# A change to a kernel

A Trainium2 kernel in raw Bass. Each change is traced through the code before it is run; then its result is given, and at the end why.

## The inputs

From the reference program:

~~~python
D_MODEL = 1024
BATCH = 1
SEQ = 256
DEPTH = 2
N_MIXERS = 4
D_FF = 2816
N_MOD = 9
EPS = 1e-6
Q_BLOCK = 128
GRID_W = 64
POOL_WINDOWS = (2, 4, 8, 16)
N_POOL = len(POOL_WINDOWS)
POOL_GROUP = D_MODEL // N_POOL
DIFF_HEADS = 8
DIFF_HEAD_DIM = D_MODEL // DIFF_HEADS // 2
DIFF_V_DIM = 2 * DIFF_HEAD_DIM
ROPE_THETA = 500000.0
ROT_DIM = DIFF_HEAD_DIM // 4
GQA_HEADS = 8
GQA_KV_HEADS = 2
GQA_HEAD_DIM = D_MODEL // GQA_HEADS
GQA_GROUP = GQA_HEADS // GQA_KV_HEADS
GQA_Q_DIM = GQA_HEADS * GQA_HEAD_DIM
GQA_KV_DIM = GQA_KV_HEADS * GQA_HEAD_DIM
AXIAL_THETA = 10000.0
AXIAL_DIM = GQA_HEAD_DIM // 2
CONV_WIDTH = 3
DEPTH_2 = 1
A_HEADS = 8
A_HEAD_DIM = 64
A_WIDTH = A_HEADS * A_HEAD_DIM
MOBA_BLOCK = 256
MOBA_TOPK = 3
MOBA_QCHUNK = 32
ROPE_THETA_2 = 10000.0
B_HEADS = 4
B_HEAD_DIM = 128
B_WIDTH = B_HEADS * B_HEAD_DIM
MLSTM_CHUNK = 64
CONV_WIDTH_2 = 4
D_FF_2 = ((8 * D_MODEL + 3 * 256 - 1) // (3 * 256)) * 256
NORM_EPS = 1e-6
IN_WIDTH = sum(IN_SIZES)
def setup_inputs(seed=0):
    out = dict(first_inputs(seed))
    for name, value in second_inputs(seed + 1).items():
        if name != "x":
            out[name + "_2"] = value
    return out
def setup_inputs(seed=0):
    import zlib
    import numpy as np
    out = dict(_drawn_inputs(seed))
    spreads = {}
    factors = {'norm_mix_g_2': 5.071,
     'b_igate_2': 200.0,
     'mlstm_norm_g_2': 23.625,
     'norm_ffn_g_2': 11.063,
     'norm_final_g_2': 21.585}
    for name, (base, spread) in spreads.items():
        noise = np.random.default_rng([zlib.crc32(name.encode()), seed]).standard_normal(out[name].shape)
        drawn = base * np.exp(spread * noise) if base else spread * noise
        out[name] = __import__('jax').numpy.asarray(drawn.astype(out[name].dtype))
    for name, factor in factors.items():
        out[name] = (out[name] * factor).astype(out[name].dtype)
    return out
~~~

## The kernel

This version passes the check below. Parts that the changes do not touch are left out, as marked.

~~~python
import math
from collections import namedtuple
from contextlib import ExitStack
import numpy as np
import concourse.bass as bass
from concourse import mybir
F32 = mybir.dt.float32
F32R = mybir.dt.float32r
ALU = mybir.AluOpType
ACT = mybir.ActivationFunctionType
AX = mybir.AxisListType
P = 128
D = 1024
S = 256
TB = S // P
KT = D // P
FF = 2816
EPS = 1e-6
PIECE = 2048
# ... lines 20 to 22 left out
RAW = 3
RING = 6
NMOD = 9
MCH = 512
A, B, T, M = 4, 5, 6, 7
# ... lines 28 to 36 left out
class Nth:
    def __init__(self, first, i=None, per=0):
        self.first, self.i, self.per = first, i, per
        self.at = first if i is None else i * per + first
    def back(self, k):
        return self.first - k if self.i is None else self.i * self.per + (self.first - k)
    def lap(self, size):
# ... lines 44 to 48 left out
    def next(self, name):
        n = self.n.get(name, 0)
        self.n[name] = n + 1
        if self.i is None:
            return Nth(n)
        return Nth(n, self.i, self.per[name])
    def seen(self, name):
        n = self.n.get(name, 0)
        return n if self.i is None else self.i * self.per[name] + n
# ... lines 58 to 98 left out
def build(nc, d, out):
# ... lines 100 to 102 left out
    def sem(name):
        return ctx.enter_context(nc.semaphore(name))
    with ctx:
        ps = ctx.enter_context(nc.psum_tensor("ps", [P, 8, BLK], F32))
        raw = sb("raw", RAW * PIECE)
        whi = sb("whi", RING * PIECE, F32R)
        wlo = sb("wlo", RING * PIECE, F32R)
# ... lines 110 to 112 left out
        xn = sb("xn", TB * D)
# ... lines 114 to 116 left out
        arena = sb("arena", 9984)
# ... lines 118 to 122 left out
        scol = sb("scol", KT)
        cact = sb("cact", KT)
        ss = sb("ss", 2)
        rstd = sb("rstd", 2)
# ... lines 127 to 130 left out
        xnt = xn[:, :].rearrange("p (t n) -> p t n", t=TB)
# ... lines 132 to 135 left out
        C_NORM, C_C, C_MIX, C_FFN, C_CONV = 0, 48, 56, 64, 72
        NROWS = 104
        def norm_col(layer, j):
            at = C_NORM + (3 * layer + j) * KT
            return cols[:, at:at + KT]
        def mod_cols(layer, v):
            at = (layer * NMOD + v) * KT
            return modc[:, at:at + KT]
        class Arena:
            def __init__(self):
                self.at = 0
            def take(self, n, parts=P):
                self.at += n
                assert self.at <= 9984, self.at
                return arena[0:parts, self.at - n:self.at]
# ... lines 151 to 158 stand in the diff
        row = arena[:, 9984 - D:9984]
        ar = Arena()
        ar.at = 4 * MCH * 2 + MCH + TB * FFW
        padded = ar.take(2 * (S + 16)).rearrange("p (k s) -> p k s", k=2)
        win = [ar.take(2 * (S + 16)).rearrange("p (k s) -> p k s", k=2) for _ in range(2)]
# ... lines 164 to 185 left out
        ar.at = rest
        qTa, kTa = rdiag[:, :], ar.take(S)
        pa2 = [ar.take(384) for _ in range(2)]
        paT = ar.take(384)
        ar.at = rest
# ... lines 191 to 195 left out
        qkc = xn[:, :].rearrange("p (k s) -> p k s", k=KT)
        diag = xn[:, 0:D].rearrange("p (k n) -> p k n", k=KT)
# ... lines 198 to 204 left out
        raw_landed = [sem(f"raw_landed{i}") for i in range(RAW)]
        w_hi, w_lo, w_used = sem("w_hi"), sem("w_lo"), sem("w_used")
        filled = {b: sem(f"filled{b}") for b in (A, B, T, M)}
        xt_done, xn_dve, xn_act = sem("xt_done"), sem("xn_dve"), sem("xn_act")
        drained = {b: sem(f"drained{b}") for b in (A, B, T, M)}
        sums_done = sem("sums_done")
        sums_read = [sem("sums_read0"), sem("sums_read1")]
        silu_done = sem("silu_done")
# ... lines 213 to 219 stand in the diff
        gate_used = sem("gate_used")
        x_ready, x_step, sq_done, rstd_v, rstd_done = sem("x_ready"), sem("x_step"), sem("sq_done"), sem("rstd_v"), sem("rstd_done")
        rdiag_ready, hf_ready, nt_hi, nt_lo = sem("rdiag_ready"), sem("hf_ready"), sem("nt_hi"), sem("nt_lo")
        x_landed, prm_landed, ident_landed = sem("x_landed"), sem("prm_landed"), sem("ident_landed")
        cols_copied = sem("cols_copied")
        row_landed, edge_landed, attn_landed, mix_landed, late_landed = (
            sem("row_landed"), sem("edge_landed"), sem("attn_landed"), sem("mix_landed"), sem("late_landed"))
        consts_set, cact_ready = sem("consts_set"), sem("cact_ready")
        out_done, y_ready = sem("out_done"), sem("y_ready")
        dve_chain, pool_chain, act_chain = sem("dve_chain"), sem("pool_chain"), sem("act_chain")
        pool_diff, pool_hi, pool_lo = sem("pool_diff"), sem("pool_hi"), sem("pool_lo")
        lam_prod, lam_exp = sem("lam_prod"), sem("lam_exp")
        roped = sem("roped")
        top_ready, probs_ready, mix_ready, head_out, out_copied = (
            sem("top_ready"), sem("probs_ready"), sem("mix_ready"), sem("head_out"), sem("out_copied"))
        heads_v, heads_rstd, heads_normed = sem("heads_v"), sem("heads_rstd"), sem("heads_normed")
        conv_in, conv_sum, conv_out, conv_done = sem("conv_in"), sem("conv_sum"), sem("conv_out"), sem("conv_done")
        gated, ob_scaled, gab_read, gab_ready = sem("gated"), sem("ob_scaled"), sem("gab_read"), sem("gab_ready")
        mask_landed, attention_over = sem("mask_landed"), sem("attention_over")
        rows_step, rows_act, rows_done = sem("rows_step"), sem("rows_act"), sem("rows_done")
        hb_ready, den_abs = sem("hb_ready"), sem("den_abs")
        den_ready, decay_in, decay_out = sem("den_ready"), sem("decay_in"), sem("decay_out")
        y_done, merged = sem("y_done"), sem("merged")
        def kn(w, k0, k, c0, n):
            return w.rearrange("(k p) n -> p k n", p=P)[:, k0:k0 + k, c0:c0 + n]
        ffns = [(d["ffn_w_gu"][0, 0], d["ffn_w_down"][0, 0]), (d["ffn_w_gu"][0, 1], d["ffn_w_down"][0, 1]),
# ... lines 246 to 256 stand in the diff
        in_blocks = [0, 512, 1024, 1536, 2048, 2560, 3072, 3592, 4104, 4616, 5128]
        def pieces_of_matrix(w, blocks, kt=KT):
            return [(kn(w, k0, 4, c0, BLK), 4) for c0 in blocks for k0 in range(0, kt, 4)]
        pool_pieces = [(d["pool_w"].rearrange("g (k p) n -> p (g k) n", p=P), 8)]
# ... lines 261 to 266 left out
        def slot(buf, n, size):
            s = n.first % size
            return buf[:, s * PIECE:(s + 1) * PIECE]
# ... lines 270 to 281 left out
        def _(sp):
            n = Tally()
            def free_slot(p):
                if p.i is not None or p.first >= RAW:
                    sp.wait_ge(w_hi, p.back(RAW - 2))
# ... lines 287 to 296 stand in the diff
                dst, landed = free_slot(n.next("piece"))
                dst = dst.rearrange("p (k n) -> p k n", k=2)
                src = w.rearrange("(j k p) n -> p k j n", p=P, k=2)
                for k in range(2):
                    sp.dma_start(dst[:, k, :], src[:, k, bass.ds(j, 1), :].rearrange("p j n -> p (j n)"))\
# ... lines 302 to 309 stand in the diff
                        load_gu(gu, i * 2 + (e + 1), 0)
                        load_gu(gu, i * 2 + (e + 1), 4)
                        load_down(down, i * 2 + e)
                    n.leave((STEPS - 1) // 2)
                load_down(down, STEPS - 1)
            def matrix(pieces):
                for src, k in pieces:
                    dst, landed = free_slot(n.next("piece"))
                    dst = dst.rearrange("p (k n) -> p k n", k=k)
                    for h in range(2):
# ... lines 320 to 325 stand in the diff
            sp.dma_start(prow[64:72, :], d["norm_ffn_g_2"].rearrange("a (k p) -> (a k) p", p=P)).then_inc(prm_landed, 16)
            sp.dma_start(prow[72:104, :], d["conv_w_2"].rearrange("a j (k p) -> (a j k) p", p=P)).then_inc(prm_landed, 16)
# ... lines 328 to 334 stand in the diff
            ffn(2)
            matrix(qkv_pieces)
            matrix(wo_pieces)
# ... lines 338 to 343 left out
            for t in range(TB):
                sp.wait_ge(y_ready, t + 1)
                sp.dma_start(out[0, t * P:(t + 1) * P, :], xnt[:, t, :]).then_inc(out_done, 16)
            sp.wait_ge(out_done, 16 * TB)
        @block.tensor
        def _(pe):
            n = Tally()
            def piece():
# ... lines 352 to 354 left out
                return whi[:, s * PIECE:(s + 1) * PIECE], wlo[:, s * PIECE:(s + 1) * PIECE]
# ... lines 356 to 366 left out
            def columns(kt, first):
                o = [None, None]
                for h in range(kt // 4):
# ... lines 370 to 372 left out
                    for t in range(TB):
                        if h == 0:
                            o[t] = bank((A, B)[t])
                        if first is not None:
# ... lines 377 to 443 left out
            def sum_chunk():
                c = n.next("chunk")
                pe.wait_ge(acc_step, c.at * KT + KT)
                o = bank(M)
# ... lines 448 to 463 stand in the diff
                mm.then_inc(filled[M], 1)
            def gate_rows(banks=(M, T)):
                g = n.next("gate")
                pe.wait_ge(diag_ready, g.at + 1)
                for h, b in enumerate(banks):
                    pe.matmul(bank(b), ones[:, :], xn[:, h * BLK:(h + 1) * BLK], start=True, stop=True)\
                      .then_inc(filled[b], 1)
            def turn_join(blocks=(0, 1)):
                for t in blocks:
                    j = n.next("join")
# ... lines 474 to 479 left out
            def turn_half(src, t, h):
                b = ((A, B), (T, M))[t][h]
                o = bank(b)
                for q in range(4):
                    mm = pe.transpose(o[:, q * P:(q + 1) * P], src[:, t, (4 * h + q) * P:(4 * h + q + 1) * P], ident[:, :])
                mm.then_inc(filled[b], 1)
            def ffn_head(f):
# ... lines 487 to 521 left out
                if MOD_HEAD[f]:
                    sum_chunk()
            def ffn_steps(f):
                def step(par, chunk):
# ... lines 526 to 529 left out
                    if chunk:
                        sum_chunk()
                step(0, MOD_SECOND[f])
                c = 2 if MOD_LOOP[f] else 0
                with pe.Fori(0, TURNS[f]) as i:
                    n.enter(i, {"piece": 6, A: 2, B: 2, T: 2, **({M: c, "chunk": c} if c else {})})
                    for e in range(2):
                        step(1 - e, MOD_LOOP[f])
                    n.leave(TURNS[f])
            def ffn(f, gated):
# ... lines 540 to 556 left out
                if MOD_LAST[f]:
                    sum_chunk()
                if gated:
# ... lines 560 to 575 left out
            def first_ffn():
# ... lines 577 to 579 left out
                d10 = down_piece()
                pe.wait_ge(drained[T], n.seen(T))
                down_block(d10, 0, 0, False, True).then_inc(sums_done, 1)
                down_block(d10, 0, 1, False, True).then_inc(w_used, 1)
# ... lines 584 to 590 stand in the diff
                wl = wl.rearrange("p (k n) -> p k n", k=KT)
                s = n.next("sums").at
                for t in range(TB):
                    sums_free(t, s)
# ... lines 595 to 632 left out
            def diff_attention():
                first = n.next("turned").at
                first_blocks(first)
                for _ in range(4):
# ... lines 637 to 640 left out
                def turn_qk(h):
                    o = bank(T)
                    for i, c0 in enumerate((0, D)):
# ... lines 644 to 647 left out
                def scores(h):
                    pe.wait_ge(drained[T], n.seen(T))
                    for c, b in enumerate((A, B)):
# ... lines 651 to 689 left out
            def second_mix():
# ... lines 691 to 766 left out
                pe.wait_ge(gated, 1)
# ... lines 768 to 776 left out
                for g, src in enumerate((va_rows[3], va_rows[1])):
                    for t in range(TB):
                        mm = pe.transpose(o[:, (2 * g + t) * 4:(2 * g + t) * 4 + 4], src[:, t * P:(t + 1) * P],
# ... lines 780 to 818 left out
            def for_b(first):
# ... lines 820 to 822 left out
                for t in range(TB):
                    o = bank((A, B)[t])
                    turned(t, 1, first)
                    for k in range(4):
                        mm = three(o, nth[:, 4 + k, t * P:(t + 1) * P], ntl[:, 4 + k, t * P:(t + 1) * P],
                                   wh[:, k, :], wl[:, k, :], k == 0, k == 3)
                    if t == 0:
# ... lines 830 to 835 stand in the diff
            pe.transpose(o[:, 0:NROWS], prow[0:NROWS, :], ident[0:NROWS, 0:NROWS])
# ... lines 837 to 847 stand in the diff
            turn_join((0,))
            ffn(1, True)
            ffn(2, True)
# ... lines 851 to 855 left out
        def _(act):
            n = Tally()
            own = Chain(act, act_chain)
            def make_hi():
                p = n.next("piece")
                act.wait_ge(raw_landed[p.first % RAW], p.lap(RAW) * 32 + 32)
                if p.i is not None or p.first >= RING:
                    act.wait_ge(w_used, p.back(RING - 2))
                s, r = p.first % RING, p.first % RAW
                nc.scalar.activation(whi[:, s * PIECE:(s + 1) * PIECE], raw[:, r * PIECE:(r + 1) * PIECE],
                                     ACT.Copy).then_inc(w_hi, 1)
            def split(k):
                for _ in range(k):
                    make_hi()
# ... lines 870 to 902 left out
            def gate_rows(scale, banks=(M, T)):
# ... lines 904 to 906 left out
                for h, b in enumerate(banks):
# ... lines 908 to 910 left out
            def squares(t):
                q = n.next("squares")
                act.wait_ge(x_ready, q.at + 1)
                junk = ps[:, 2 * t:2 * t + 2, :].rearrange("p b n -> p (b n)")
                nc.scalar.activation(junk, x[:, t, :], ACT.Square, accum_out=ss[:, t:t + 1]).then_inc(sq_done, 1)
            def second_half(t, j, g_cols, shift):
                act.wait_ge(xt_done, 4 * j + 2 * t + 2)
                if t == 0:
                    act.wait_ge(g_ready, j + 1)
                for q in range(4):
                    k = 4 + q
                    e = nc.scalar.activation(xnt[:, t, k * P:(k + 1) * P], ps[:, 2 * t + 1, q * P:(q + 1) * P],
                                             ACT.Identity, scale=g_cols[:, k:k + 1],
                                             bias=0.0 if shift is None else shift[:, k:k + 1])
                e.then_inc(xn_act, 1)
            def x_hi(t, j):
                for h in range(2):
                    act.wait_ge((xn_dve, xn_act)[h], 2 * j + t + 1)
                    nc.scalar.activation(nth[:, 4 * h:4 * h + 4, t * P:(t + 1) * P],
                                         xnt[:, t, h * BLK:(h + 1) * BLK].rearrange("p (k s) -> p k s", k=4),
                                         ACT.Copy).then_inc(nt_hi, 1)
            def join(g_cols, shift, splits, squared=1, tail=None):
                j = n.next("join").at
                squares(0)
                split(splits[0])
                if squared == 2:
                    squares(0)
                if tail is not None:
                    gated_half(1, full_at(B, tail + 1))
                split(splits[1])
                if tail is not None and squared == 2:
                    one_hi(0, 1)
                second_half(0, j, g_cols, shift)
                if tail is not None and squared == 1:
                    one_hi(0, 1)
                x_hi(0, j)
                split(splits[2])
                for _ in range(squared):
                    squares(1)
                split(splits[3])
                return j
# ... lines 952 to 987 left out
            def keep_row():
                o = full(M)
                nc.scalar.activation(gate[0:1, 0:BLK], o[0:1, :], ACT.Copy).then_inc(drained[M], 1)
                skip_chunk(True)
# ... lines 992 to 1015 left out
            def pool():
                for g in range(4):
                    act.wait_ge(pool_diff, g + 1)
                    src = win[(g + 1) % 2][:, :, 8:8 + S]
                    nc.scalar.activation(nth[:, 2 * g:2 * g + 2, :], src, ACT.Copy).then_inc(pool_hi, 1)
# ... lines 1021 to 1165 left out
                    split(1)
                turned_hi()
                split(2)
            act.sem_inc(w_hi, 1)
# ... lines 1170 to 1181 stand in the diff
            skip_chunk(MOD_LAST[0])
            j = n.next("join").at
            for t in range(TB):
                squares(t)
            for t in range(TB):
                second_half(t, j, scol, mod_cols(0, 3))
            pool()
            norm = scol, mod_cols(0, 6)
            j = join(*norm, (1, 0, 0, 0))
            at = ffn(1, j, norm, True)
            norm = scol, mod_cols(1, 0)
            j = join(*norm, (2, 1, 1, 1), tail=at)
            at = ffn(2, j, norm, True)
            norm = scol, mod_cols(1, 3)
            j = join(*norm, (2, 1, 1, 1), tail=at)
            diff_attention(j, *norm)
            norm = scol, mod_cols(1, 6)
            j = join(*norm, (2, 0, 1, 1))
            at = ffn(3, j, norm, True)
            norm = cols[:, C_MIX:C_MIX + KT], None
            j = join(*norm, (2, 1, 1, 1), squared=2, tail=at)
            second_mix(j, norm[0])
            norm = cols[:, C_FFN:C_FFN + KT], None
            j = join(*norm, (2, 0, 1, 1))
            at = ffn(4, j, norm, False)
            squares(0)
            gated_half(1, full_at(B, at + 1))
            one_hi(0, 1)
            squares(1)
        @block.vector
        def _(dve):
# ... lines 1213 to 1215 left out
            def make_lo():
# ... lines 1217 to 1219 left out
                hi = whi[:, s * PIECE:(s + 1) * PIECE].bitcast(F32)
                v.tensor_tensor(wlo[:, s * PIECE:(s + 1) * PIECE], raw[:, r * PIECE:(r + 1) * PIECE], hi,
                                ALU.subtract).then_inc(w_lo, 1)
            def split(k):
                for _ in range(k):
                    make_lo()
# ... lines 1226 to 1237 left out
                return ps[:, b, :]
            def add_chunk(first=None):
                c = n.next("chunk")
                for k in range(KT):
# ... lines 1242 to 1249 stand in the diff
                        dve.wait_ge(acc_step, c.at * KT + k)
                        e = v.scalar_tensor_tensor(acc, src, cact[:, k:k + 1], acc, ALU.mult, ALU.add)
                    e.then_inc(acc_step, 1)
            def keep_chunk(at):
                o = full(M)
                v.tensor_tensor(modc[:, bass.ds(at, 4)], o[:, 0:4], modb[:, bass.ds(at, 4)], ALU.add)\
                 .then_inc(drained[M], 1)
            def keep_own_chunk(at):
                n.next(M)
                keep_chunk(at)
            def chunk_at(layer, chunk):
                return layer * NMOD * KT + chunk * 4
# ... lines 1262 to 1281 left out
            def ffn_head(f, j, g_cols, shift):
                pass_by(A)
                product(0, A)
                first_half(1, j, g_cols, shift)
                split(1)
                one_lo(0, 0)
                x_lo(1)
# ... lines 1289 to 1302 left out
            def ffn_steps(f):
                if MOD_HEAD[f]:
                    add_chunk()
                    keep_chunk(chunk_at(*MOD_HEAD[f]))
                if MOD_SECOND[f]:
                    add_chunk()
                inner()
                inner_lo(0)
                if MOD_SECOND[f]:
                    keep_chunk(chunk_at(*MOD_SECOND[f]))
                c = 2 if MOD_LOOP[f] else 0
# ... lines 1314 to 1325 left out
            def ffn(f, j, cols_, gated):
# ... lines 1327 to 1332 left out
                if MOD_LAST[f]:
                    add_chunk()
# ... lines 1335 to 1337 left out
                if MOD_LAST[f]:
                    keep_chunk(chunk_at(*MOD_LAST[f]))
                if gated:
                    pass_by(M, B)
            def joined(t, last, gated=(M, B)):
                s = n.next(f"sums {t}")
                if t == 0:
                    dve.wait_ge(sums_done, s.at + 1)
                else:
                    dve.wait_ge(w_used, last + 2)
                o = ps[:, 2 * t:2 * t + 2, :].rearrange("p b n -> p (b n)")
                if gated:
                    if t == 0:
                        for b in gated:
                            dve.wait_ge(drained[b], n.seen(b))
                    v.tensor_tensor(xnt[:, t, :], o, gate[:, :], ALU.mult).then_inc(sums_read[t], 1)
                    dve.wait_ge(sums_read[t], s.at + 1)
                    v.engine_nop().then_inc(gate_used, 1)
                    v.tensor_tensor(x[:, t, :], x[:, t, :], xnt[:, t, :], ALU.add).then_inc(x_ready, 1)
                else:
                    v.tensor_tensor(x[:, t, :], x[:, t, :], o, ALU.add).then_inc(sums_read[t], 1)
                    dve.wait_ge(sums_read[t], s.at + 1)
                    v.engine_nop().then_inc(x_ready, 1)
                n.next("x")
            def normalized(t):
                dve.wait_ge(x_ready, n.seen("x"))
                if t == 0:
                    dve.wait_ge(row_landed, 32)
                dve.wait_ge(rstd_done, n.next("rstd").at + 1)
                v.scalar_tensor_tensor(x[:, t, :], x[:, t, :], rstd[:, t:t + 1], row, ALU.mult, ALU.mult)\
                 .then_inc(x_ready, 1)
                n.next("x")
            def norm_cols(g_cols, scale):
                dve.wait_ge(drained[M], n.seen(M))
                own.link(v.scalar_tensor_tensor(scol[:, :], scale, 1.0, g_cols, ALU.add, ALU.mult))
                own.wait()
            def first_half(t, j, g_cols, shift):
                dve.wait_ge(xt_done, 4 * j + 2 * t + 1)
                for k in range(4):
                    e = v.tensor_scalar(xnt[:, t, k * P:(k + 1) * P], ps[:, 2 * t, k * P:(k + 1) * P],
                                        g_cols[:, k:k + 1], None if shift is None else shift[:, k:k + 1],
                                        ALU.mult, *(() if shift is None else (ALU.add,)))
                e.then_inc(xn_dve, 1)
            def x_lo(t):
                for h in range(2):
                    dve.wait_ge(nt_hi, n.next("turned half").at + 1)
                    at = nth[:, 4 * h:4 * h + 4, t * P:(t + 1) * P]
                    v.tensor_tensor(ntl[:, 4 * h:4 * h + 4, t * P:(t + 1) * P],
                                    xnt[:, t, h * BLK:(h + 1) * BLK].rearrange("p (k s) -> p k s", k=4),
                                    at.bitcast(F32), ALU.subtract).then_inc(nt_lo, 1)
            def join(g_cols, shift, splits, last, gated=(M, B), scale=None, final=False, tail=False):
                j = n.next("join").at
                if scale is not None:
# ... lines 1391 to 1402 stand in the diff
                    split(splits[1])
                n.next("rstd")
                if tail:
                    n.next(B)
                    product(1, B)
                if final:
                    one_lo(0, 1)
                first_half(0, j, g_cols, shift)
                if tail and not final:
                    one_lo(0, 1)
# ... lines 1413 to 1423 stand in the diff
                n.next("rstd")
                return j, (g_cols, shift)
            def blocks_head(j, cols_, p, keep):
                pass_by(A)
                first_half(1, j, *cols_)
                split(1)
                x_lo(1)
# ... lines 1431 to 1435 left out
            def turned_lo():
                for t in range(TB):
                    for h in range(2):
# ... lines 1439 to 1445 left out
                        v.engine_nop().then_inc(drained[b], 1)
            def pool(j):
# ... lines 1448 to 1452 left out
                for g, w in enumerate(WINDOWS):
# ... lines 1454 to 1458 left out
                    src, lo, hi = padded, 1, S + 16
                    own.link(v.tensor_tensor(win[0][:, :, 1:hi], src[:, :, 0:hi - 1], src[:, :, 1:hi], ALU.add))
                    for j in range(1, g + 1):
                        m = 1 << (j - 1)
                        src, dst = win[(j - 1) % 2], win[j % 2]
                        lo, hi = lo + m, hi - m
                        own.wait()
                        own.link(v.tensor_tensor(dst[:, :, lo:hi], src[:, :, lo - m:hi - m], src[:, :, lo + m:hi + m],
# ... lines 1467 to 1482 left out
                    v.engine_nop().then_inc(pool_lo, 1)
                    keep_own_chunk(chunk_at(*MOD_POOL[g]))
# ... lines 1485 to 1547 left out
            def second_mix(j, cols_):
# ... lines 1549 to 1553 left out
                v.tensor_tensor(gz, o[:, 0:16].rearrange("p (t g) -> p t g", t=TB),
                                gbias.unsqueeze(1).to_broadcast([P, TB, 8]), ALU.add).then_inc(gated, 1)
                v.engine_nop().then_inc(drained[M], 1)
# ... lines 1557 to 1561 left out
                for b in range(2):
# ... lines 1563 to 1568 left out
                    v.engine_nop().then_inc(conv_in, 1)
                    dve.wait_ge(conv_in, 2 * b + 2)
                    v.engine_nop().then_inc(drained[A], 1)
                    dve.wait_ge(roped, 4)
                    o = [full(T), full(M)]
                    for q in range(4):
# ... lines 1575 to 1581 left out
                        for j in range(4):
                            tap = cols[:, C_CONV + 8 * j + k:C_CONV + 8 * j + k + 1]
                            src = pad[:, j:j + S]
# ... lines 1585 to 1594 left out
                        v.engine_nop().then_inc(conv_done, 1)
                    v.engine_nop().then_inc(drained[T], 1)
                    v.engine_nop().then_inc(drained[M], 1)
# ... lines 1598 to 1608 left out
                v.engine_nop().then_inc(ob_scaled, 1)
                dve.wait_ge(mask_landed, 32)
                turned_before = n.seen(M)
                def masked(h):
# ... lines 1613 to 1624 left out
                    v.engine_nop().then_inc(drained[A], 1)
# ... lines 1626 to 1645 left out
                v.engine_nop().then_inc(attention_over, 1)
# ... lines 1647 to 1658 left out
                v.engine_nop().then_inc(drained[T], 1)
# ... lines 1660 to 1662 left out
                v.engine_nop().then_inc(rows_step, 1)
# ... lines 1664 to 1666 left out
                def decays(h):
# ... lines 1668 to 1676 left out
                    v.engine_nop().then_inc(drained[T], 1)
                    v.engine_nop().then_inc(decay_in, 1)
                for h in range(HB):
# ... lines 1680 to 1686 left out
                    v.engine_nop().then_inc(drained[A], 1)
# ... lines 1688 to 1705 left out
                v.engine_nop().then_inc(y_done, 1)
                turned_lo()
                dve.wait_ge(gab_ready, 1)
                for t in range(TB):
# ... lines 1710 to 1717 left out
                    v.engine_nop().then_inc(sums_read[t], 1)
                for c in range(2):
                    split(1)
                    sig = gab[:, :, 2 * BLK:3 * BLK] if c == 0 else gab2
                    for t, b in enumerate((A, B)):
# ... lines 1723 to 1727 left out
                        v.engine_nop().then_inc(drained[b], 1)
# ... lines 1729 to 1731 left out
                                                 sig[:, t, :], ALU.add))
                own.wait()
                for t in range(TB):
                    v.engine_nop().then_inc(merged, 1)
# ... lines 1736 to 1758 stand in the diff
                add_chunk()
            norm_cols(norm_col(0, 1), mod_cols(0, 4))
            v.engine_nop().then_inc(g_ready, 1)
            pass_by(M, B)
            j = n.next("join").at
            for t in range(TB):
                joined(t, START["pool"] - 1)
                n.next("rstd")
            keep_chunk(chunk_at(*MOD_LAST[0]))
            for t in range(TB):
                first_half(t, j, scol[:, :], mod_cols(0, 3))
            pool(j)
            j, norm = join(**normed(0, 2), splits=(0, 0, 0), last=START["ffn1"] - 1, gated=(M, T))
            ffn(1, j, norm, True)
            j, norm = join(**normed(1, 0), splits=(2, 1, 1), last=START["ffn2"] - 1, tail=True)
            ffn(2, j, norm, True)
            j, norm = join(**normed(1, 1), splits=(2, 1, 1), last=START["qkv"] - 1, tail=True)
            diff_attention(j, norm)
            j, norm = join(**normed(1, 2), splits=(1, 1, 0), last=START["ffn3"] - 1, gated=(M, T))
            ffn(3, j, norm, True)
            j, norm = join(cols[:, C_MIX:C_MIX + KT], None, splits=(1, 1, 2), last=START["in"] - 1, final=True, tail=True)
            second_mix(j, norm)
            j, norm = join(cols[:, C_FFN:C_FFN + KT], None, splits=(1, 1, 0), last=START["ffn4"] - 1, gated=None)
            ffn(4, j, norm, False)
            for t in range(TB):
                joined(t, START["end"] - 1, None)
# ... lines 1785 to 1789 left out
                dve.wait_ge(rstd_done, n.next("rstd").at + 1)
                v.scalar_tensor_tensor(xnt[:, t, :], x[:, t, :], rstd[:, t:t + 1], row, ALU.mult, ALU.mult)\
                 .then_inc(y_ready, 1)
        @block.gpsimd
        def _(pool):
# ... lines 1795 to 1797 left out
            def load_chunk(layer, chunk):
                c = n.next("chunk")
                src = d["mod_w"][layer].rearrange("(k p) n -> p k n", p=P)
                for h in range(2):
                    if c.i is not None or c.first:
# ... lines 1803 to 1815 stand in the diff
                    n.enter(i, {"chunk": 2})
                    for e in range(2):
                        load_chunk(layer, i * 2 + (first + e))
                    n.leave(TURNS[f])
            def load_chunks(f):
                if MOD_HEAD[f]:
                    load_chunk(*MOD_HEAD[f])
                if MOD_SECOND[f]:
                    load_chunk(*MOD_SECOND[f])
                if MOD_LOOP[f]:
                    load_loop(f)
                if MOD_LAST[f]:
                    load_chunk(*MOD_LAST[f])
            def diagonals(layer, v):
                cols_ = mod_cols(layer, v)
                g.tensor_tensor(diag, ident[:, :].unsqueeze(1).to_broadcast([P, KT, P]),
                                cols_.unsqueeze(2).to_broadcast([P, KT, P]), ALU.mult).then_inc(diag_ready, 1)
            def rms(times=1, turn=True):
                for t in range(TB):
                    for _ in range(times):
                        r = n.next("rstd").at
# ... lines 1837 to 1840 left out
                        g.tensor_tensor(rstd[:, t:t + 1], ss[:, t:t + 1], power[:, 0:1], ALU.pow)\
                         .then_inc(rstd_done, 1)
                    if turn:
                        pool.wait_ge(rstd_done, r + 1)
                        g.tensor_scalar(rdiag[:, t * P:(t + 1) * P], ident[:, :], rstd[:, t:t + 1], None, ALU.mult)\
                         .then_inc(rdiag_ready, 1)
            def pool_signal(s):
                g.engine_nop().then_inc(s, 1)
# ... lines 1849 to 1865 left out
            def banks_of(f, gated=True):
                skip(a=11, b=11 + gated, t=14 if f else 13,
                     m=bool(MOD_HEAD[f]) + bool(MOD_SECOND[f]) + (2 * TURNS[f] if MOD_LOOP[f] else 0) + bool(MOD_LAST[f]) + gated)
            def join(times=1):
                rms(times)
# ... lines 1871 to 1891 stand in the diff
            pool.wait_ge(nt_lo, 4)
            diag_of(0, 2, n.seen(M) + 2)
            banks_of(0)
            pool.wait_ge(acc_step, KT * n.n["chunk"])
            load_own_chunk(*MOD_POOL[0], 0)
            join()
            for j in range(1, 4):
                load_own_chunk(*MOD_POOL[j], 0, (2 + j, n.n[M] + 2 * j - 1))
            skip(m=8)
            pool.wait_ge(pool_lo, 4)
            diag_of(0, 5, n.seen(M) - 8)
            skip(t=1, m=1)
            join()
# ... lines 1905 to 1907 left out
            diag_of(0, 8, n.seen(M))
# ... lines 1909 to 1913 left out
            join()
            load_chunks(2)
            pool.wait_ge(nt_lo, 12)
            diag_of(1, 2, n.seen(M))
            banks_of(2)
            join()
# ... lines 1920 to 1924 left out
            for t in range(TB):
# ... lines 1926 to 1928 left out
                tmp = [xn[:, 256 * i:256 * i + 256].rearrange("p (h j) -> p h j", j=half) for i in range(4)]
# ... lines 1930 to 1934 left out
            diag_of(1, 5, n.seen(M) - H1)
            skip(t=1, m=1)
            pool.wait_ge(out_copied, H1)
            head_rms(2 * H1, P)
            skip(a=1, b=1, t=1, m=1)
            join()
# ... lines 1941 to 1947 stand in the diff
            pool.dma_start(mask_k, d["mask_k"]).then_inc(mask_landed, 16)
            pool.dma_start(row, broadcast(d["final_g"], D)).then_inc(row_landed, 16)
            pool.dma_start(w8, d["w_in_2"][0].rearrange("(k p) n -> p k n", p=P)[:, :, GATE_COL:GATE_COL + 8])\
# ... lines 1951 to 1954 left out
            join(2)
# ... lines 1956 to 1962 left out
            for t in range(TB):
# ... lines 1964 to 1966 left out
                tmp = [xn[:, 512 * i:512 * i + 512].rearrange("p (h j) -> p h j", j=half) for i in range(4)]
# ... lines 1968 to 1981 left out
            join()
# ... lines 1983 to 1997 left out
~~~

## The check

Each version is built for the chip and then run in the instruction-level simulator with its race detector on. The run must end, and the outputs must be finite and agree with the reference within bounds. A version can fail by a data race, a semaphore race, a deadlock, NaN or inf, wrong values, a read of memory that it has not written, or a refusal by the build. The simulator fills memory that was never written with NaN and refuses most reads of bytes that still belong to an earlier tile. The race detector takes semaphore waits and drains, with what follows from them, as order. Queue order serves between TensorE's matmuls and transposes, except in the row-tile case below; on another engine it does not order a compute instruction's write after an earlier compute instruction's read, whatever the distance. It also counts as data races, when nothing orders them, two engines on one PSUM bank and 32-partition quadrant, reads included; two matmuls from different row tiles of one tiling mode into one bank and quadrant; and two Pool instructions in which different Q7 cores both read or both write the same 16 partitions, the cores being counted from each operand's start partition. A wait on an engine's compute instruction covers its earlier compute instructions. Most reads of SBUF or PSUM bytes last written under another tensor's name are refused, padding included.

## Change 1, to the kernel above

~~~diff
--- before.py
+++ after.py
@@ -151,8 +151,9 @@
         ar = Arena()
         mraw = [ar.take(4 * MCH).rearrange("p (k n) -> p k n", k=4) for _ in range(2)]
         acc = ar.take(MCH)
-        mfirst = mraw + [arena[:, 5504 + 4 * MCH * i:5504 + 4 * MCH * (i + 1)].rearrange("p (k n) -> p k n", k=4)
-                         for i in range(2)]
+        def halves(buf, at):
+            return [buf[:, at + 4 * MCH * i:at + 4 * MCH * (i + 1)].rearrange("p (k n) -> p k n", k=4) for i in range(2)]
+        mfirst = [mraw, halves(arena, 5504), halves(raw, PIECE), [xn[:, :].rearrange("p (k n) -> p k n", k=4), mraw[0]]]
         sil = ar.take(TB * FFW).rearrange("p (t n) -> p t n", t=TB)
         prow = ar.take(P)
         brow = [ar.take(P, 72) for _ in range(2)]
@@ -213,7 +214,8 @@
         h_ready = sem("h_ready")
         ht_hi, ht_lo = sem("ht_hi"), sem("ht_lo")
         mod_landed = [sem("mod_landed0"), sem("mod_landed1")]
-        first_landed, first_used = [sem(f"first_landed{i}") for i in range(4)], sem("first_used")
+        first_landed = [[sem(f"first_landed{i}{h}") for h in range(2)] for i in range(4)]
+        first_used = sem("first_used")
         c_landed, g_ready = sem("c_landed"), sem("g_ready")
         acc_step, acc_ready, acc_used, modc_ready = sem("acc_step"), sem("acc_ready"), sem("acc_used"), sem("modc_ready")
         diag_ready, gate_ready, gate_step = sem("diag_ready"), sem("gate_ready"), sem("gate_step")
@@ -246,11 +248,11 @@
                 (d["ffn_w_gu"][1, 0], d["ffn_w_down"][1, 0]), (d["ffn_w_gu"][1, 1], d["ffn_w_down"][1, 1]),
                 (d["w_gate_up_2"][0], d["w_down_2"][0])]
         MOD_FIRST = [(0, j) for j in range(4)]
-        MOD_HEAD = [(0, 4), None, None, None, None]
-        MOD_SECOND = [(0, 5), (1, 1), (1, 9), (1, 17), None]
-        MOD_LOOP = [(0, 6), (1, 2), (1, 10), None, None]
-        MOD_LAST = [(0, 14), (1, 8), (1, 16), None, None]
-        MOD_POOL = [(0, 15), (0, 16), (0, 17), (1, 0)]
+        MOD_HEAD = [None, None, None, (1, 16), None]
+        MOD_SECOND = [(0, 4), (1, 0), (1, 8), (1, 17), None]
+        MOD_LOOP = [(0, 5), (1, 1), (1, 9), None, None]
+        MOD_LAST = [(0, 13), (1, 7), (1, 15), None, None]
+        MOD_POOL = [(0, 14), (0, 15), (0, 16), (0, 17)]
         TURNS = [4, 3, 3, 3, 3]
         START = {"ffn0": 0, "pool": 33, "ffn1": 34, "ffn2": 67, "qkv": 100, "wo": 112, "ffn3": 116, "in": 149,
                  "out": 175, "ffn4": 179, "end": 212}
@@ -287,10 +289,12 @@
                     sp.wait_ge(w_lo, p.back(RAW - 2))
                 s = p.first % RAW
                 return raw[:, s * PIECE:(s + 1) * PIECE], raw_landed[s]
-            def load_gu(w, j, k0):
+            def load_gu(w, j, k0, behind=()):
                 dst, landed = free_slot(n.next("piece"))
                 dst = dst.rearrange("p (k g n) -> p k g n", k=4, g=2)
                 src = w.rearrange("(k p) (g n) -> p k g n", p=P, g=2)
+                for s, count in behind:
+                    sp.wait_ge(s, count)
                 for g in range(2):
                     sp.dma_start(dst[:, :, g, :], src[:, k0:k0 + 4, g, bass.ds(j * FFW, FFW)]).then_inc(landed, 16)
             def load_down(w, j):
@@ -302,8 +306,8 @@
                       .then_inc(landed, 16)
             def ffn(f):
                 gu, down = ffns[f]
-                load_gu(gu, 0, 0)
-                load_gu(gu, 0, 4)
+                load_gu(gu, 0, 0, [(first_landed[2][0], 16), (first_landed[2][1], 16)] if f == 0 else ())
+                load_gu(gu, 0, 4, [(acc_step, KT)] if f == 0 else ())
                 with sp.Fori(0, (STEPS - 1) // 2) as i:
                     n.enter(i, {"piece": 6})
                     for e in range(2):
@@ -320,6 +324,7 @@
                         sp.dma_start(dst[:, h * k // 2:(h + 1) * k // 2, :],
                                      src[:, h * k // 2:(h + 1) * k // 2, :]).then_inc(landed, 16)
             sp.dma_start(cact[:, :], d["c_cols"]).then_inc(c_landed, 16)
+            sp.dma_start(x, d["x"][0].rearrange("(t p) n -> p t n", p=P)).then_inc(x_landed, 16)
             sp.dma_start(prow[0:48, :], d["norm_g"].rearrange("l j (k p) -> (l j k) p", p=P)).then_inc(prm_landed, 16)
             sp.dma_start(prow[48:56, :], d["c"].rearrange("a (k p) -> (a k) p", p=P)).then_inc(prm_landed, 16)
             sp.dma_start(prow[56:64, :], d["norm_mix_g_2"].rearrange("a (k p) -> (a k) p", p=P)).then_inc(prm_landed, 16)
@@ -328,7 +333,6 @@
             for l in range(2):
                 sp.dma_start(brow[l], d["mod_b"][l, :].rearrange("(k p) -> k p", p=P)).then_inc(prm_landed, 16)
             sp.dma_start(ident[:, :], d["ident"]).then_inc(ident_landed, 16)
-            sp.dma_start(x, d["x"][0].rearrange("(t p) n -> p t n", p=P)).then_inc(x_landed, 16)
             ffn(0)
             matrix(pool_pieces)
             ffn(1)
@@ -448,16 +452,17 @@
                 for q in range(MCH // P):
                     mm = pe.matmul(o[:, q:q + 1], acc[:, q * P:(q + 1) * P], ones[:, 0:1], start=True, stop=True)
                 mm.then_inc(filled[M], 1)
-            def own_chunk(lap):
+            def own_chunk(i, lap):
                 o = bank(M)
                 for k in range(KT):
                     if k % 4 == 0:
-                        pe.wait_ge(first_landed[k // 4], 16 * lap)
-                    mm = pe.matmul(o[0:1, :], cact[:, k:k + 1], mfirst[k // 4][:, k % 4, :],
+                        pe.wait_ge(first_landed[i][k // 4], 16 * lap)
+                    mm = pe.matmul(o[0:1, :], cact[:, k:k + 1], mfirst[i][k // 4][:, k % 4, :],
                                    start=(k == 0), stop=(k == KT - 1))
                     if k == 3:
                         mm.then_inc(first_used, 1)
                 mm.then_inc(filled[M], 1)
+            def turn_row():
                 o = bank(M)
                 for q in range(MCH // P):
                     mm = pe.matmul(o[:, q:q + 1], gate[0:1, q * P:(q + 1) * P], ones[0:1, 0:1], start=True, stop=True)
@@ -584,7 +589,8 @@
                 sum_chunk()
             def pool():
                 for j in range(4):
-                    own_chunk(3 + j)
+                    own_chunk(0, 2 + j)
+                    turn_row()
                 gate_rows()
                 wh, wl = piece()
                 wh = wh.rearrange("p (k n) -> p k n", k=KT)
@@ -830,6 +836,8 @@
                         mm.then_inc(filled[A], 1)
                 mm.then_inc(w_used, 1)
             pe.sem_inc(w_used, 1)
+            pe.wait_ge(cact_ready, 1)
+            own_chunk(0, 1)
             pe.wait_ge(prm_landed, 16 * 7)
             pe.wait_ge(ident_landed, 16)
             o = bank(A)
@@ -837,11 +845,12 @@
             pe.transpose(o[:, 128:200], brow[0][:, :], ident[0:72, 0:72])
             pe.transpose(o[:, 256:328], brow[1][:, :], ident[0:72, 0:72]).then_inc(filled[A], 1)
             pe.wait_ge(consts_set, 3)
-            pe.wait_ge(cact_ready, 1)
-            for j in range(2):
-                own_chunk(j + 1)
-                sum_chunk()
+            turn_row()
             turn_join((0,))
+            sum_chunk()
+            own_chunk(1, 1)
+            turn_row()
+            sum_chunk()
             first_ffn()
             turn_join()
             pool()
@@ -1170,12 +1179,18 @@
             act.wait_ge(c_landed, 16)
             nc.scalar.activation(cact[:, :], cact[:, :], ACT.Silu).then_inc(cact_ready, 1)
             pass_by(A)
+            norm = scol, mod_cols(0, 0)
+            squares(0)
+            squares(1)
+            keep_row()
+            n.next(M)
             split(2)
-            for _ in range(2):
-                keep_row()
-                n.next(M)
-            norm = scol, mod_cols(0, 0)
-            j = join(*norm, (2, 0, 1, 1))
+            keep_row()
+            n.next(M)
+            j = n.next("join").at
+            second_half(0, j, *norm)
+            x_hi(0, j)
+            split(4)
             ffn_head(0, j, *norm)
             ffn_steps(0)
             gate_rows(0.5, (M, B))
@@ -1242,8 +1257,8 @@
                     if k % 4 == 0 and first is None:
                         dve.wait_ge(mod_landed[k // 4], c.back(2) * 16 + 16)
                     elif k % 4 == 0:
-                        dve.wait_ge(first_landed[2 + k // 4], 16 * first)
-                    src = (mraw if first is None else mfirst[2:])[k // 4][:, k % 4, :]
+                        dve.wait_ge(first_landed[first][k // 4], 16)
+                    src = (mraw if first is None else mfirst[first])[k // 4][:, k % 4, :]
                     if k == 0:
                         e = v.tensor_scalar(acc, src, cact[:, 0:1], None, ALU.mult)
                     else:
@@ -1391,12 +1406,7 @@
                     norm_cols(g_cols, scale)
                     g_cols = scol[:, :]
                 v.engine_nop().then_inc(g_ready, 1)
-                if last is None:
-                    dve.wait_ge(x_landed, 16)
-                    v.engine_nop().then_inc(x_ready, 1)
-                    n.next("x")
-                else:
-                    joined(0, last, gated)
+                joined(0, last, gated)
                 split(splits[0])
                 if final:
                     normalized(0)
@@ -1413,11 +1423,7 @@
                 x_lo(0)
                 if not final:
                     split(splits[1])
-                if last is None:
-                    v.engine_nop().then_inc(x_ready, 1)
-                    n.next("x")
-                else:
-                    joined(1, last, gated)
+                joined(1, last, gated)
                 split(splits[2])
                 if final:
                     normalized(1)
@@ -1736,23 +1742,34 @@
                 turned_lo()
                 split(2)
             v.engine_nop().then_inc(w_lo, 1)
+            dve.wait_ge(x_landed, 16)
+            for t in range(TB):
+                v.engine_nop().then_inc(x_ready, 1)
+                n.next("x")
+                n.next("rstd")
             o = full(A)
             v.tensor_copy(cols[:, :], o[:, 0:NROWS]).then_inc(cols_copied, 1)
             v.tensor_copy(modb[:, 0:72], o[:, 128:200]).then_inc(cols_copied, 1)
             v.tensor_copy(modb[:, 72:144], o[:, 256:328]).then_inc(cols_copied, 1)
             v.engine_nop().then_inc(drained[A], 1)
-            split(2)
             dve.wait_ge(cols_copied, 3)
             dve.wait_ge(cact_ready, 1)
             for j in range(2):
-                add_chunk(j + 1)
-                keep_own_chunk(chunk_at(*MOD_FIRST[2 * j]))
-                keep_chunk(chunk_at(*MOD_FIRST[2 * j + 1]))
+                add_chunk(2 + j)
+                keep_own_chunk(chunk_at(*MOD_FIRST[j]))
+                keep_chunk(chunk_at(*MOD_FIRST[2 + j]))
+                if j == 0:
+                    split(2)
             def modulated(layer, j):
                 return norm_col(layer, j), mod_cols(layer, 3 * j), mod_cols(layer, 3 * j + 1)
             def normed(layer, j):
                 return {"g_cols": norm_col(layer, j), "shift": mod_cols(layer, 3 * j), "scale": mod_cols(layer, 3 * j + 1)}
-            j, norm = join(**normed(0, 0), splits=(1, 1, 0), last=None)
+            norm_cols(norm_col(0, 0), mod_cols(0, 1))
+            v.engine_nop().then_inc(g_ready, 1)
+            j, norm = n.next("join").at, (scol[:, :], mod_cols(0, 0))
+            first_half(0, j, *norm)
+            x_lo(0)
+            split(2)
             ffn_head(0, j, *norm)
             ffn_steps(0)
             if MOD_LAST[0]:
@@ -1803,13 +1820,15 @@
                         pool.wait_ge(acc_step, c.at * KT + (4 * h + 4 - KT))
                     pool.dma_start(mraw[h], src[:, 4 * h:4 * h + 4, bass.ds(chunk * MCH, MCH)])\
                         .then_inc(mod_landed[h], 16)
-            def load_own_chunk(layer, chunk, h0, used=None, by=(first_used, filled[M])):
+            def load_own_chunk(layer, chunk, i, used=None):
                 src = d["mod_w"][layer].rearrange("(k p) n -> p k n", p=P)
                 for h in range(2):
                     if used is not None:
-                        pool.wait_ge(by[h], used[h])
-                    pool.dma_start(mfirst[h0 + h], src[:, 4 * h:4 * h + 4, chunk * MCH:(chunk + 1) * MCH])\
-                        .then_inc(first_landed[h0 + h], 16)
+                        pool.wait_ge((first_used, filled[M])[h], used[h])
+                    if i == 3 and h:
+                        pool.wait_ge(first_used, 1)
+                    pool.dma_start(mfirst[i][h], src[:, 4 * h:4 * h + 4, chunk * MCH:(chunk + 1) * MCH])\
+                        .then_inc(first_landed[i][h], 16)
             def load_loop(f):
                 layer, first = MOD_LOOP[f]
                 with pool.Fori(0, TURNS[f]) as i:
@@ -1871,21 +1890,18 @@
             def diag_of(layer, v, chunks):
                 pool.wait_ge(drained[M], chunks)
                 diagonals(layer, v)
+            for j in (0, 2, 1, 3):
+                load_own_chunk(*MOD_FIRST[j], j)
             g.memset(power[:, :], -0.5).then_inc(consts_set, 1)
             g.memset(ones[:, :], 1.0).then_inc(consts_set, 1)
             g.memset(small[:, :], 0.0).then_inc(consts_set, 1)
             pool.wait_ge(consts_set, 3)
-            for j, (l, c) in enumerate(MOD_FIRST):
-                if j % 2 == 0:
-                    load_own_chunk(l, c, 0, None if j < 2 else (1, 1))
-                else:
-                    load_own_chunk(l, c, 2, None if j < 2 else (4, 8), 2 * [acc_step])
             n.n["chunk"] = 2
-            pool.wait_ge(first_used, 2)
+            pool.wait_ge(ident_landed, 16)
+            join()
             pool.wait_ge(filled[M], 4)
             pool.wait_ge(acc_step, 16)
             skip(a=1, m=6)
-            join()
             pool.dma_start(row, broadcast(d["pool_scale"], D)).then_inc(row_landed, 16)
             pool.dma_start(edge.rearrange("p g e j -> p (g e j)"), d["edge"]).then_inc(edge_landed, 16)
             load_chunks(0)
@@ -1941,7 +1957,7 @@
             pool.wait_ge(nt_lo, 20)
             load_chunks(3)
             pool.wait_ge(nt_lo, 24)
-            diag_of(1, 8, n.seen(M) + 1)
+            diag_of(1, 8, n.seen(M) + 2)
             banks_of(3)
             pool.wait_ge(drained[M], n.seen(M))
             pool.dma_start(mask_q, d["mask_q"]).then_inc(mask_landed, 16)
~~~

### Trace

1. Hunks in order.
   - `mfirst` becomes four pairs: 0 = `mraw`; 1 = arena 5504..9600; 2 = `raw` 2048..6144 (slots 1, 2); 3 = all of `xn` plus `mraw[0]`.
   - `first_landed` becomes 4×2 semaphores.
   - The `MOD_*` chunk schedule is shifted.
   - SP: `load_gu` gains `behind`; the `x` load moves earlier.
   - PE: `own_chunk(i, lap)` and `turn_row` are separated; pool laps become `2 + j`; the prologue is reordered.
   - ACT: the first join is unrolled.
   - DVE: `add_chunk(2 + j)`, `x_ready` early, first join unrolled, `last is None` arms dropped.
   - Pool: loads are issued in order 0, 2, 1, 3, `join()` moves earlier, `diag_of(1, 8, ...)` uses +2.

2. Bounds. Each half is 4*512 = 2048 fp32. `raw` has 3*2048 = 6144 columns, so slots 1 and 2 end exactly at 6144. `xn` has TB*D = 2048. Arena 9600 is below 9984. All are fp32 SBUF operands of DMA, matmul or DVE. Four more semaphores are small against the 256 on the core, of which some are reserved. No overrun is found.

3. Chunk coverage. Layer 0: first 0..3, second 4, loop 5..12 (4 turns of 2), last 13, pool 14..17. Layer 1: ffn1 has 0, 1..6, 7; ffn2 has 8, 9..14, 15; ffn3 has head 16 and second 17. All 18 of each layer appear once. Vector v needs chunks 2v and 2v+1.
   - `norm_cols(norm_col(0, 1), mod_cols(0, 4))` needs 8, 9: in the loop.
   - `normed(0, 2)` needs 12..15: loop, last and pool.
   - `normed(1, 0)` needs (1,0)..(1,3): ffn1. `normed(1, 1)` needs 6..9: ffn1's loop and last, then ffn2. `normed(1, 2)` needs 12..15: ffn2.
   - The joins run after those stages, so no vector is read before it is made.

4. Gate diagonals. `diag_of(0, 2, n.seen(M) + 2)`: `skip(a=1,m=6)` gives 6, so the wait is for 8. M use 6 is chunk 4 and use 7 is chunk 5 in the first loop turn. All loads of `load_chunks(0)` are issued before the wait, so it cannot starve the loop. `diag_of(1, 8, ... + 2)` waits for head and second, which are 16 and 17. `banks_of` counts `MOD_HEAD` itself. `diag_of(0, 8)` needs 16 and 17, both in the pool stage.

5. Does a head in ffn3 fit the engines? PE prints `if MOD_HEAD[f]: sum_chunk()` at the end of `ffn_head`. DVE prints `add_chunk(); keep_chunk(...)` at the start of `ffn_steps`, before `inner()`, so the keep waits on a sum that needs nothing later from DVE. `acc` is rewritten by the second chunk only after `keep_chunk` has waited for the sum's fill. Pool's second load waits on `acc_step` of the preceding chunk's same half. ACT's skip for the head is among lines left out.

6. First loads against `mraw[0]`. Chunk 3's second half goes into `mraw[0]`, which holds chunk 0's first half. The line is `if i == 3 and h: pool.wait_ge(first_used, 1)`. PE raises `first_used` on the k == 3 matmul of `own_chunk(0, 1)`, the last read of `mraw[0]`. PE gets there with `cact_ready` and `first_landed[0]` only, both independent of Pool's later memsets. That closes the race and the possible cycle.

7. `raw` slots 1 and 2. Piece 0 uses slot 0, untouched by chunk 2. Piece 1 waits `(acc_step, KT)`, i.e. 8. `add_chunk(2)` is DVE's first chunk, c.at = 0, so 8 means all its reads are complete. Piece 2 (slot 2) is issued later on SP. DVE's first `split(2)` stands after that chunk, and ACT's `split(2)` after its first `keep_row`; neither is upstream of acc_step 8. No cycle.

8. `xn` holds chunk 3's first half. DVE reads it at k = 0..3 of `add_chunk(3)`, and then waits `acc_step` for k = 4..7, which proves k = 3 complete. `first_half(0)` therefore writes `xnt` after a waited read. ACT's `second_half` waits `g_ready` 1, raised by DVE after those waits. Ordered.

9. Bank M sequence on PE: own 0 (use 0), turn_row (1), sum (2), own 1 (3), turn_row (4), sum (5). ACT takes 0, passes 1 if `skip_chunk(True)` counts one, passes 2 by `n.next(M)`, takes 3. DVE takes 1 and 2, then 4 and 5: `MOD_FIRST[0]`, `[2]`, `[1]`, `[3]`, matching own chunks 0, 1 and added chunks 2, 3. The second `keep_row` overwrites `gate` after fill 4, which covers the earlier `turn_row` reads on PE.

10. PE prologue: `turn_join((0,))` now precedes the first `sum_chunk`. It needs rdiag, which needs Pool `join()`, then ACT `squares`, then `x_ready`, then `x_landed`. DVE raises both `x_ready` counts first. Pool waits `consts_set` and `ident_landed` before `join()`, and `filled[M]` 4 after it. Under the old position, fill 4 behind a turn_join awaiting rdiag would have been a cycle; the move removes it. `turn_row` uses `ones` after `consts_set` 3. The early `squares(1)` writes banks 2 and 3, which hold nothing yet, and PE's transposes there follow its completion through rdiag.

11. Split counts. ACT: 2 + (2+0+1+1) = 6 before, 2 + 4 = 6 now. DVE: 2 + 2 before, 2 + 2 now. Could ACT's `split(4)` stall? Piece 5 needs slot 2, freed by w_lo of piece 2, which DVE makes in `split(2)` after `x_lo(0)`; ACT's `x_hi(0)` precedes its split. It advances. Counters "x", "rstd", "join" and g_ready each move as before.

12. Reuse by Pool. `load_chunks(0)` writes `mraw[0]` with a built-in wait of only 12, while chunk 3 reads that half at steps 13..16. The earlier `pool.wait_ge(acc_step, 16)` covers it. `mraw[1]`, and arena 5504.. under `row` (8960..9984), were read by own chunks 0 and 1; `filled[M]` 4 covers both.

13. Pool stage laps: `first_landed[0]` was raised once, so laps 2..5 are right. `first_used` is 2 after the prologue, and the load of j waits 2 + j = 3, 4, 5: right. The first pool load waits `acc_step` for every added chunk.

14. Weighing: no race, cycle or misplaced chunk is found. The riskiest access is chunk 3's DMA into `mraw[0]` and that buffer's reload, closed by `first_used` 1 and `acc_step` 16. What remains is ACT's left-out count for a head in ffn3. The forecast is a pass.

Verdict before the run: it passes the check (chance of passing: 87 in 100).

### Result

The version passed the check. It also gave the right result on a Trainium2 chip.

## Why change 1 passed

A near version failed with a data race:

~~~text
RaceCondition: Single-core race (core 0)
WRITE(arena) without proper synchronization with prior op READ(arena) which is PE instruction #34, but this WRITE is only synchronized with PE instructions through #27. The current op is SDMA packets on SWDGE queue 0 (qPoolDynamic) engines 0,1,2,3,4,5,6,7,8,9,10,11,12,13,14,15 (#8 on engine 0).
Prior Instruction I-882 :  PE Matmult out=[dt.float32@ps_set+3584:[[4096, 1], [1, 512]]] in=[dt.float32@arena_set+8576:[[9984, 128], [1, 512]], dt.float32@cact_set+6:[[8, 128], [1, 1]]] start_tensor_calc=False stop_tensor_calc=False tile_size=(128, 32) tile_position=(0, 0) 
[cut]
~~~

From that version to this one:

~~~diff
--- before.py
+++ after.py
@@ -1900,5 +1900,5 @@
             pool.wait_ge(ident_landed, 16)
             join()
-            pool.wait_ge(filled[M], 1)
+            pool.wait_ge(filled[M], 4)
             pool.wait_ge(acc_step, 16)
             skip(a=1, m=6)
~~~

The easiest place to break is the `row` load right after Pool's waits. `row` is `arena[:, 9984 - D:9984]`, columns 8960 to 9983. `halves(arena, 5504)` covers 5504 to 9599, so chunk 1's weights overlap it.

Before the change DVE read that buffer, and `pool.wait_ge(acc_step, 16)` covered it. Now `own_chunk(1, 1)` reads it on PE, and the kept line `pool.wait_ge(filled[M], 4)` protects it. The fills of bank M run own 0, turn_row, sum, own 1, so 4 is the last matmul of `own_chunk(1, 1)`.

The near version waits for 1. Its message names a PE read at arena+8576 with `cact` column 6. That is 7552 + 2*512, i.e. k = 6 of chunk 1, reaching column 9087 and so into `row`. "Only synchronized with PE instructions through #27" fits the first `sum_chunk`. `acc_step` 16 implies that point, because DVE's `keep_chunk` comes before the second `add_chunk`. Counting k = 0..6 on from #27 gives #34.

The message does not name the write's source line; the load of `d["pool_scale"]` is the likely one. The deciding rule, from the check and the message, is that a DMA write needs a wait covering the earlier PE read.

The trace in hindsight. The forecast was right. Step 12 decided it: it placed `row` at 8960..9984 over the arena buffer, read by own chunk 1, and closed it with `filled[M]` 4, which the near version's message confirms. Step 14 ranks the `mraw[0]` accesses as riskiest and omits this one. Step 5 left ACT's skip for the new ffn3 head open, and step 9 rested on `skip_chunk(True)` counting one; both sit in left-out lines, and the pass settles both for the simulator. The correct result on the chip agrees.

To carry over. When a change moves the reads of a reused SBUF region from one engine to another, recheck which semaphore count covers the last read before the next DMA into it. Here DVE's `acc_step` no longer covered the region and PE's fourth fill did.
